# A change to a kernel

A Trainium2 kernel in raw Bass. Each change is traced through the code before it is run; then its result is given, and at the end why.

## The inputs

From the reference program:

~~~python
D_MODEL = 1024
BATCH = 1
SEQ = 512
DEPTH = 1
NSA_HEADS = 16
NSA_KV_GROUPS = 2
NSA_HEADS_PER_GROUP = NSA_HEADS // NSA_KV_GROUPS
NSA_HEAD_DIM = 64
CMP_BLOCK = 32
CMP_STRIDE = 16
CMP_HIDDEN = 256
SLC_BLOCK = 64
SLC_TOPN = 16
WINDOW = 512
Q_BLOCK = 128
ROPE_THETA = 500000.0
ROPE_DIM = NSA_HEAD_DIM // 4
FORCED_SCORE = 1.0e4
RET_HEADS = 8
RET_KEY_DIM = 64
RET_VAL_DIM = 128
RET_CHUNK = 128
RET_ROPE_THETA = 10000.0
D_FF = 2816
EPS = 1e-6
GN_EPS = 1e-5
NEG_INF = -1e30
NSA_Q_W = NSA_HEADS * NSA_HEAD_DIM
NSA_KV_W = NSA_KV_GROUPS * NSA_HEAD_DIM
NSA_GATE_W = 3 * NSA_HEADS
RET_QK_W = RET_HEADS * RET_KEY_DIM
RET_V_W = RET_HEADS * RET_VAL_DIM
IN_WIDTHS = (NSA_Q_W, NSA_KV_W, NSA_KV_W, NSA_KV_W, NSA_KV_W, NSA_KV_W, NSA_KV_W,
             NSA_GATE_W, RET_QK_W, RET_QK_W, RET_V_W, RET_V_W, 2 * D_MODEL)
D_IN = sum(IN_WIDTHS)
CHUNK = 64
SB_HEADS = 8
SB_HEAD_DIM = 64
SB_WIDTH = SB_HEADS * SB_HEAD_DIM
DA_HEADS = 4
DA_HEAD_DIM = 64
N_SUB = 3
NEG = -1e30
def setup_inputs(seed=0):
    out = dict(first_inputs(seed))
    for name, value in second_inputs(seed + 1).items():
        if name != "x":
            out[name + "_2"] = value
    return out
def setup_inputs(seed=0):
    import zlib
    import numpy as np
    out = dict(_drawn_inputs(seed))
    spreads = {}
    factors = {'ffn1_norm': 5.087,
     'mix_norm': 3.817,
     'cmp_pos_emb': 15.469,
     'ret_gn_gain': 22.806,
     'ffn2_norm': 19.424,
     'final_norm': 7.937,
     'b_ada_2': 3.785,
     'da_lambda_q1_2': 64.0,
     'da_lambda_k1_2': 64.0,
     'da_subln_2': 19.064,
     'norm_pre_2': 4.032,
     'norm_post_2': 4.082,
     'da_lambda_q2_2': 8.0,
     'da_lambda_k2_2': 7.623}
    for name, (base, spread) in spreads.items():
        noise = np.random.default_rng([zlib.crc32(name.encode()), seed]).standard_normal(out[name].shape)
        drawn = base * np.exp(spread * noise) if base else spread * noise
        out[name] = __import__('jax').numpy.asarray(drawn.astype(out[name].dtype))
    for name, factor in factors.items():
        out[name] = (out[name] * factor).astype(out[name].dtype)
    return out
~~~

## The kernel

This version passes the check below. Parts that the changes do not touch are left out, as marked.

~~~python
from contextlib import ExitStack, contextmanager
import numpy as np
import concourse.bass as bass
from concourse import mybir
F32 = mybir.dt.float32
F32R = mybir.dt.float32r
BF16 = mybir.dt.bfloat16
ALU = mybir.AluOpType
ACT = mybir.ActivationFunctionType
AX = mybir.AxisListType
P = 128
T = 512
TB = T // P
D = 1024
KD = D // P
FF = 2816
KF = FF // P
EPS = 1e-6
GN_EPS = 1e-5
DH = 64
SCALE = DH ** -0.5
N_CMP = (T - 32) // 16 + 1
UNIT = 1024
RING = 4
LOOKAHEAD = 3
LAMBDA_INIT = 0.8 - 0.6 * 1.0
ADA = 9 * D
ADA_CHUNK = ADA // 8
DOWN_TILES = (8, 8, KF - 16)
VG_W = 2 * P + 48
NEG = -1.0e30
SPANS = {0: (0, T), 1: (T, T - P), 3: (2 * T - P, P), 2: (2 * T, T - 2 * P)}
SPAN_ORDER = (0, 1, 3, 2)
START = 256
class Mark:
    def __init__(self, eng, base, offset, loop):
        self.eng, self.base, self.offset, self.loop = eng, base, offset, loop
class Loop:
    def __init__(self, start, per, names):
        self.start, self.per, self.names, self.i, self.n, self.open = start, per, names, None, 0, True
class Counts:
    def __init__(self, nc, sems, learned):
        self.nc, self.sems, self.count = nc, sems, {e: START for e in sems}
        self.pending, self.seen = {}, {}
        self.learned, self.k, self.loop_now, self.tail = learned, 0, None, None
    def mark(self, eng, instr, name=None):
        instr.then_inc(self.sems[eng], 1)
        self.count[eng] += 1
        lp = self.loop_now
        if lp is None:
            return Mark(eng, self.count[eng], 0, None)
        off = self.count[eng] - lp.start[eng]
        if name:
            lp.names[name] = (eng, off)
        return Mark(eng, lp.start[eng], off, lp)
    def wait(self, on, *marks):
        for m in marks:
            if m is None:
                continue
            if m.loop is None:
                self.need(on, m.eng, None, m.base)
            elif m.loop.open:
                self.need(on, m.eng, m.loop, m.base + m.offset)
            else:
                self.need(on, m.eng, None, m.base + (m.loop.n - 1) * m.loop.per[m.eng] + m.offset)
    def wait_last_turn(self, on, *names):
        lp = self.loop_now or self.tail
        for name in names:
            if lp is None or name not in lp.names:
                continue
            eng, off = lp.names[name]
            if lp.open:
                self.need(on, eng, lp, lp.start[eng] + off - lp.per[eng])
            else:
                self.need(on, eng, None, lp.start[eng] + (lp.n - 1) * lp.per[eng] + off)
    def need(self, on, eng, loop, value):
        mine = (on.engine, eng, loop)
        if self.seen.get(mine, -1) < value:
            self.pending.setdefault(on.engine, {})[mine] = value
            self.seen[mine] = value
    def flush_all(self):
        for on in (self.nc.tensor, self.nc.scalar, self.nc.vector, self.nc.gpsimd, self.nc.sync):
            self.ready(on)
    def ready(self, on):
        for (_, eng, loop), value in self.pending.pop(on.engine, {}).items():
            on.wait_ge(self.sems[eng], value if loop is None else loop.i * loop.per[eng] + value)
        return on
    @contextmanager
    def loop(self, n):
        key = self.k
        self.k += 1
        known = self.learned.get(key)
        per = known[0] if known else {e: 1 for e in self.sems}
        lp = Loop(dict(self.count), per, dict(known[1]) if known else {})
        lp.n = n
        self.loop_now = lp
        before = dict(self.seen)
# ... lines 98 to 106 left out
        if known:
            assert took == per
        self.learned[key] = (took, lp.names)
        for e in self.sems:
            self.count[e] = lp.start[e] + n * took[e]
def stream_plan():
    ffn_up, ffn_down = ([UNIT] * 4, KF // 2), ([w * P for w in DOWN_TILES] * 4, 2)
    plan = [
        ("a.ffn1.up", *ffn_up), ("a.ffn1.down", *ffn_down),
        ("a.in.fm", [UNIT] * 4, 5), ("a.in.vg", [2 * VG_W] * 4, 1), ("a.in.vr", [UNIT] * 4, 2),
        ("a.cmp", [UNIT] * 8, 1), ("a.in.gr", [UNIT] * 4, 2),
        ("a.merge", [UNIT] * 4, 8), ("a.out", [UNIT] * 4, 2),
        ("a.ffn2.up", *ffn_up), ("a.ffn2.down", *ffn_down),
        ("b.ffn1.up", *ffn_up), ("b.ffn1.down", *ffn_down),
        ("b.in.fm", [UNIT] * 4, 4), ("b.in.tm", [UNIT] * 4, 2),
        ("b.merge", [UNIT] * 12, 2), ("b.out", [UNIT] * 4, 2),
        ("b.ffn2.up", *ffn_up), ("b.ffn2.down", *ffn_down),
    ]
    out, unit, off = {}, 0, 0
    for name, widths, n in plan:
        out[name] = dict(widths=widths, n=n, unit=unit, off=off)
        unit += len(widths) * n
        off += P * sum(widths) * n
    return out, unit, off
class Builder:
    tensor = property(lambda self: self.c.ready(self.nc.tensor))
    vector = property(lambda self: self.c.ready(self.nc.vector))
    scalar = property(lambda self: self.c.ready(self.nc.scalar))
    gpsimd = property(lambda self: self.c.ready(self.nc.gpsimd))
    def __init__(self, nc, dram, out, learned, stack):
        self.nc, self.dram, self.out = nc, dram, out
        self.plan, self.n_units, _ = stream_plan()
        self.stack = stack
        sem = lambda name: stack.enter_context(nc.semaphore(name))
        self.c = Counts(nc, {e: sem("done_" + e) for e in ("pe", "act", "dve", "pool")}, learned)
        self.landed = [sem(f"unit_landed{r}") for r in range(RING)]
        self.hi_done, self.lo_done = sem("unit_hi"), sem("unit_lo")
        self.used = sem("unit_used")
        self.const_sem, self.ada_sem = sem("const_landed"), [sem(f"ada_landed{k}") for k in range(4)]
# ... lines 146 to 150 left out
    def at(self, name, shape, dtype, offset):
        size = int(np.prod(shape[1:])) * (2 if dtype == BF16 else 4)
        return self.nc.alloc_sbuf_tensor_at(name, list(shape), dtype, offset=offset), offset + size
    def place(self, offset, *specs):
        got = []
        for name, shape, dtype in specs:
            t, offset = self.at(name, shape, dtype, offset)
            offset = (offset + 31) // 32 * 32
            got.append(t)
        assert offset <= self.nc.sbuf_usable_end, (specs[0][0], offset)
        return got, offset
    def pe(self, ins, name=None):
        return self.c.mark("pe", ins, name)
    def act(self, ins, name=None):
        return self.c.mark("act", ins, name)
    def dve(self, ins, name=None):
        return self.c.mark("dve", ins, name)
    def pool(self, ins, name=None):
        return self.c.mark("pool", ins, name)
    def wait(self, on, *marks):
        self.c.wait(on, *marks)
    def barrier(self):
        nc = self.nc
        engs = [("pe", nc.tensor), ("act", nc.scalar), ("dve", nc.vector), ("pool", nc.gpsimd)]
        marks = [self.c.mark(n, e.drain()) for n, e in engs]
        for _, e in engs:
            self.wait(e, *marks)
        self.last_barrier = marks
    def load_units(self, name, i):
        nc, ph = self.nc, self.plan[name]
        turn = sum(ph["widths"])
        off = 0
        for u, w in enumerate(ph["widths"]):
            g = ph["unit"] + u
            if i is None:
                start = ph["off"] + P * off
                nc.sync.wait_ge(self.lo_done, g + 1)
                src = self.dram["wstream"][bass.ds(start, P * w)]
            else:
                start = i * (P * turn) + (ph["off"] + P * off)
                nc.sync.wait_ge(self.lo_done, i * len(ph["widths"]) + (g + 1))
                src = self.dram["wstream"][bass.ds(start, P * w)]
            nc.sync.dma_start(self.raw[:, g % RING, 0:w], src.rearrange("(p n) -> p n", p=P)
                              ).then_inc(self.landed[g % RING], 16)
            off += w
    def split_unit(self, name, u, i):
        nc, ph = self.nc, self.plan[name]
        g, per = ph["unit"] + u, len(ph["widths"])
        s = g % RING
        at = (lambda v: v) if i is None else (lambda v: i * per + v)
        nc.scalar.wait_ge(self.landed[s], 16 * (g // RING + 1) if i is None
                          else i * (16 * (per // RING)) + 16 * (g // RING + 1))
        nc.scalar.wait_ge(self.used, at(g + 1))
        self.scalar.activation(self.split[:, s, 0, :], self.raw[:, s, :], ACT.Copy
                             ).then_inc(self.hi_done, 1)
        nc.gpsimd.wait_ge(self.hi_done, at(g + 1))
        self.gpsimd.tensor_tensor(self.split[:, s, 1, :], self.raw[:, s, :],
                                self.split[:, s, 0, :].bitcast(F32), ALU.subtract
                                ).then_inc(self.lo_done, 1)
    def three_passes(self, out, w_at, x_hi, x_lo, slot, first, last, weight_moves=False):
        w_hi, w_lo = self.split[:, slot, 0, w_at], self.split[:, slot, 1, w_at]
        for k, (w, x) in enumerate(((w_hi, x_hi), (w_hi, x_lo), (w_lo, x_hi))):
            lhs, rhs = (x, w) if weight_moves else (w, x)
            mm = self.tensor.matmul(out, lhs, rhs, start=first and k == 0, stop=last and k == 2)
        return mm
    def unit_ready(self, name, u, i):
        g, per = self.plan[name]["unit"] + u, len(self.plan[name]["widths"])
        self.nc.tensor.wait_ge(self.lo_done, RING + g + 1 if i is None else i * per + (RING + g + 1))
        return g % RING
    def unit_result(self, on, name, u, i):
        g, per = self.plan[name]["unit"] + u, len(self.plan[name]["widths"])
        on.wait_ge(self.used, RING + g + 1 if i is None else i * per + (RING + g + 1))
    def phase(self, name, compute, evacuate):
        ph = self.plan[name]
        per, n = len(ph["widths"]), ph["n"]
        final = ph["unit"] + per * n == self.n_units
        def turn(i, ahead):
            self.load_units(name, i)
            for u in range(per):
                slot = self.unit_ready(name, u, i)
                compute(u, i, slot).then_inc(self.used, 1)
                if u < ahead:
                    self.split_unit(name, u + LOOKAHEAD, i)
                evacuate(u, i)
        self.c.tail = None
        if final:
            with self.c.loop(n - 1) as i:
                turn(i, per)
            self.peeled = n - 1
            ph2 = dict(ph, unit=ph["unit"] + per * (n - 1), off=ph["off"] + P * sum(ph["widths"]) * (n - 1), n=1)
            self.plan[name] = ph2
            turn(None, per - LOOKAHEAD)
            self.plan[name] = ph
        elif n == 1:
            turn(None, per)
        else:
            with self.c.loop(n) as i:
                turn(i, per)
        self.c.tail = None
    def load_table(self, tile, src):
        self.scalar.dma_start(tile, src).then_inc(self.table_sem, 16)
        self.tables += 16
    def tables_here(self, *engines):
        for e in engines:
            e.wait_ge(self.table_sem, self.tables)
    def square_into_ssq(self, src, idx, after=()):
        nc, c, slot = self.nc, self.c, idx % 2
# ... lines 258 to 268 left out
    def clear_ssq(self):
        self.ssq_last = self.dve(self.vector.memset(self.ssq[:, :], 0.0))
# ... lines 271 to 296 left out
    def split_pair(self, dst_hi, dst_lo, src, after):
        nc = self.nc
        self.wait(nc.scalar, after)
        h = self.act(self.scalar.activation(dst_hi, src, ACT.Copy))
        self.wait(nc.vector, h)
        return self.dve(self.vector.tensor_tensor(dst_lo, src, dst_hi.bitcast(F32), ALU.subtract))
    def normed_to_hs(self, gain, shift=None):
# ... lines 304 to 306 left out
        for k in range(KD):
# ... lines 308 to 310 left out
            m = self.dve(self.vector.scalar_tensor_tensor(tmp, self.x[:, k, :], gain[:, k:k + 1], r,
                                                        ALU.mult, ALU.mult))
            if shift is not None:
                self.wait(nc.vector, m)
                m = self.dve(self.vector.tensor_scalar(tmp, tmp, shift[:, k:k + 1], None, ALU.add))
            last[s] = self.split_pair(self.hs[:, 0, k, :], self.hs[:, 1, k, :], tmp, m)
    def ffn(self, pre, residual):
        nc, c = self.nc, self.c
        def up(u, i, slot):
            if u % 2 == 0:
                c.wait_last_turn(nc.tensor, f"silu{u // 2}")
            else:
                c.wait_last_turn(nc.tensor, f"mul{u // 2}")
            for k in range(KD):
                mm = self.three_passes(self.ps[:, u, :], slice(k * P, (k + 1) * P), self.hs[:, 0, k, :],
                                       self.hs[:, 1, k, :], slot, k == 0, k == KD - 1)
            return mm
        nc.scalar.preload_act_table(ACT.Silu)
        silu = {}
        def up_evac(u, i):
# ... lines 331 to 343 left out
            self.wait(nc.scalar, m)
            h = self.act(self.scalar.activation(self.a_s[:, 0, ft, :], self.tmp[:, 2 + f, :], ACT.Copy))
            self.wait(nc.vector, h)
            self.dve(self.vector.tensor_tensor(self.a_s[:, 1, ft, :], self.tmp[:, 2 + f, :],
                                             self.a_s[:, 0, ft, :].bitcast(F32), ALU.subtract), f"lo{f}")
        self.phase(pre + ".up", up, up_evac)
        self.barrier()
        def down(u, i, slot):
            mt, part = u // 3, u % 3
            if part == 0:
                c.wait_last_turn(nc.tensor, f"resid{mt}")
            k0 = sum(DOWN_TILES[:part])
            for k in range(DOWN_TILES[part]):
                mm = self.three_passes(self.ps[:, mt, :], slice(k * P, (k + 1) * P),
                                       self.a_s[:, 0, k0 + k, :], self.a_s[:, 1, k0 + k, :], slot,
                                       k0 + k == 0, k0 + k == KF - 1)
            return mm
        def down_evac(u, i):
            if u % 3 == 2:
                self.unit_result(nc.vector, pre + ".down", u, i)
                residual(u // 3, i, 4)
        self.clear_ssq()
        self.phase(pre + ".down", down, down_evac)
        self.barrier()
    def add_residual(self, scale):
        nc = self.nc
        def residual(mt, i, per_turn):
            k = mt if i is None else i * per_turn + mt
            if i is None:
                k = self.peeled * per_turn + mt
            m = self.dve(self.vector.scalar_tensor_tensor(self.x[:, k, :], self.ps[:, mt, :], scale,
                                                        self.x[:, k, :], ALU.mult, ALU.add), f"resid{mt}")
            self.square_into_ssq(self.x[:, k, :], mt, after=(m,))
        return residual
    def keep_output(self):
        nc = self.nc
        def residual(mt, i, per_turn):
            k = (self.peeled * per_turn + mt) if i is None else i * per_turn + mt
            m = self.dve(self.vector.tensor_copy(self.y[:, k, :], self.ps[:, mt, :]), f"resid{mt}")
            self.square_into_ssq(self.y[:, k, :], mt, after=(m,))
        return residual
    def post_norm_residual(self, coef):
        nc = self.nc
        r = self.rstd_rows()
        done = []
        for k in range(KD):
            s = k % 2
            m = self.dve(self.vector.scalar_tensor_tensor(self.y[:, k, :], self.y[:, k, :],
                                                        coef[:, k:k + 1], r, ALU.mult, ALU.mult))
            self.wait(nc.vector, m)
            done.append(self.dve(self.vector.tensor_tensor(self.x[:, k, :], self.x[:, k, :],
                                                         self.y[:, k, :], ALU.add)))
        self.clear_ssq()
        for k in range(KD):
            self.square_into_ssq(self.x[:, k, :], k % 2, after=(done[k],))
    def fm_tile(self, u, slot, bank, src, k_from=0, k_n=KD):
        for k in range(k_n):
            mm = self.three_passes(self.ps[:, bank, :], slice((k_from + k) * P, (k_from + k + 1) * P),
                                   src[0][:, k, :], src[1][:, k, :], slot, k == 0, k == k_n - 1)
        return mm
    def fm_project(self, name, dst, func=ACT.Copy, hook=None):
        nc, c = self.nc, self.c
        def compute(u, i, slot):
            c.wait_last_turn(nc.tensor, f"evac{u}")
            return self.fm_tile(u, slot, u, self.h_parts)
        def evac(u, i):
            t = i * 4 + u
            if u % 2 == 0 or func != ACT.Copy:
                self.unit_result(nc.scalar, name, u, i)
                self.act(self.scalar.activation(dst[:, t, :], self.ps[:, u, :], func), f"evac{u}")
            else:
                self.unit_result(nc.vector, name, u, i)
                self.dve(self.vector.tensor_copy(dst[:, t, :], self.ps[:, u, :]), f"evac{u}")
            if hook:
                hook(u, i)
        self.phase(name, compute, evac)
    def tm_project(self, name, parts, width, hook=None):
        nc, c = self.nc, self.c
        in_loop = self.plan[name]["n"] > 1
        def compute(u, i, slot):
            if u == 0 and in_loop:
                c.wait_last_turn(nc.tensor, "tm_act", "tm_dve")
            for kk in range(2):
                k = 2 * u + kk
                for b in range(TB):
                    mm = self.three_passes(self.ps[:, 4 + b, 0:width], slice(kk * width, (kk + 1) * width),
                                           self.hs[:, 0, k, b * P:(b + 1) * P],
                                           self.hs[:, 1, k, b * P:(b + 1) * P], slot,
                                           k == 0, k == KD - 1, weight_moves=True)
            return mm
        def evac(u, i):
            if u == 3:
                self.unit_result(nc.scalar, name, u, i)
                self.unit_result(nc.vector, name, u, i)
                for b in range(TB):
                    for dst, src in parts(b, i, self.ps[:, 4 + b, 0:width]):
                        if b % 2 == 0:
                            self.act(self.scalar.activation(dst, src, ACT.Copy), "tm_act")
                        else:
                            self.dve(self.vector.tensor_copy(dst, src), "tm_dve")
            if hook:
                hook(u, i)
        self.phase(name, compute, evac)
    def ada_chunk(self, chunk, u, i, turn_name):
        nc, c = self.nc, self.c
        for kk in range(2):
            k = 2 * u + kk
            slot = 2 * (u % 2) + kk
            n_before = (chunk * 4 + u) if i is None else i * 4 + (chunk * 4 + u)
            nc.sync.wait_ge(self.ada_free, n_before + 1)
            start = (chunk * KD + k) * P * ADA_CHUNK
            start = start if i is None else i * (KD * P * ADA_CHUNK) + start
            nc.sync.dma_start(self.ada_w[:, slot, :], self.dram["w_ada"][bass.ds(start, P * ADA_CHUNK)]
                              .rearrange("(p n) -> p n", p=P)).then_inc(self.ada_sem[slot], 16)
            landed = 16 * ((chunk * 4 + u) // 2 + 1)
            nc.vector.wait_ge(self.ada_sem[slot], landed if i is None else i * 32 + landed)
            if k == 0:
                if i is not None:
                    c.wait_last_turn(nc.vector, "ada_sum")
                elif self.ada_sum is not None:
                    self.wait(nc.vector, self.ada_sum)
                m = self.dve(self.vector.tensor_scalar(self.ada_acc[:, :], self.ada_w[:, slot, :],
                                                     self.c_silu[:, 0:1], None, ALU.mult))
            else:
                self.wait(nc.vector, self.ada_prev)
                m = self.dve(self.vector.scalar_tensor_tensor(self.ada_acc[:, :], self.ada_w[:, slot, :],
                                                            self.c_silu[:, k:k + 1], self.ada_acc[:, :],
                                                            ALU.mult, ALU.add))
            self.ada_prev = m
        self.wait(nc.vector, m)
        self.vector.sem_inc(self.ada_free, 1)
        if u == 3:
            self.wait(nc.tensor, m)
            if i is not None:
                c.wait_last_turn(nc.tensor, "ada_out")
            elif self.ada_out is not None:
                self.wait(nc.tensor, self.ada_out)
            nine = ADA_CHUNK // P
            for t in range(nine):
                mm = self.tensor.matmul(self.ps[:, self.ada_bank, t:t + 1], self.ada_acc[:, t * P:(t + 1) * P],
                                      self.ones[:, 0:1], start=True, stop=True)
            m = self.pe(mm, "ada_sum")
            self.ada_sum = m
            self.wait(nc.vector, m)
            cols = (bass.ds(chunk * nine, nine) if i is None
                    else bass.ds(i * nine + chunk * nine, nine))
            self.ada_out = self.dve(self.vector.tensor_tensor(self.mod[:, cols], self.ps[:, self.ada_bank, 0:nine],
                                                            self.b_ada[:, cols], ALU.add), "ada_out")
    def rope(self, out, x, perm, cos, sin, bank, scratch, n=T, free=(), after=()):
        nc = self.nc
        self.wait(nc.tensor, *after, *free)
        m = self.pe(self.tensor.matmul(self.ps[:, bank, 0:n], perm, x, start=True, stop=True))
        self.wait(nc.vector, *after, *free)
        a = self.dve(self.vector.tensor_tensor(scratch[:, 0:n], x, cos, ALU.mult))
        self.wait(nc.vector, m, a)
        b = self.dve(self.vector.tensor_tensor(out, self.ps[:, bank, 0:n], sin, ALU.mult))
        self.wait(nc.vector, a, b)
        return self.dve(self.vector.tensor_tensor(out, out, scratch[:, 0:n], ALU.add))
    def pieces(self, n, score, prob, v_rows, v_width, take):
        nc, c = self.nc, self.c
        probs, turned, taken, evacs = {}, {}, {}, {}
        def keys(s):
            return (s % TB + 1) * P
        for step in range(n + 2):
# ... lines 508 to 516 left out
            if 0 <= step - 1 < n:
                s, bank = step - 1, 2 + (step - 1) % 2
                self.wait(nc.tensor, probs[s])
                if s < 2:
                    c.wait_last_turn(nc.tensor, f"evac{n - 2 + s}")
                else:
                    self.wait(nc.tensor, evacs[s - 2])
# ... lines 524 to 531 left out
                else:
                    self.wait(eng, self.pv_mark[s % 2])
                src, dst = self.ps[:, bank, 0:keys(s)], self.pt[:, s % 2, 0:keys(s)]
                evacs[s] = (self.act(self.scalar.activation(dst, src, ACT.Copy), f"evac{s}") if s % 2 == 0
                            else self.dve(self.vector.tensor_copy(dst, src), f"evac{s}"))
            if 0 <= step - 2 < n or (step == n + 1):
                for s in ([step - 2] if step <= n else [n - 1]):
# ... lines 539 to 557 left out
    def softmax(self, s, src, keys, free, free_name, scale, name):
        nc, c = self.nc, self.c
        mx, nb = self.small[:, s:s + 1], self.small[:, 16 + s:17 + s]
        m = self.dve(self.vector.tensor_reduce(mx, src, AX.X, ALU.max))
        self.wait(nc.vector, m)
        m = self.dve(self.vector.tensor_scalar(nb, mx, -scale, None, ALU.mult))
        self.wait(nc.scalar, m, free)
        if free_name:
            c.wait_last_turn(nc.scalar, free_name)
            c.wait_last_turn(nc.scalar, f"take{s}")
        return self.act(self.scalar.activation(self.pb[:, s % 2, 0:keys], src, ACT.Exp, bias=nb, scale=scale,
                                             accum_out=self.sums[:, s:s + 1]), name)
    def turn_back(self, src, bank, after):
        nc = self.nc
        self.wait(nc.tensor, *after)
        for b in range(TB):
            mm = self.tensor.transpose(self.ps[:, bank, b * P:(b + 1) * P], src[:, b, :], self.ident[:, :])
        return self.pe(mm, "turned_back")
# ... lines 576 to 663 left out
    def gate_retention(self, ret_hi, ret_lo, att_hi, att_lo):
        nc, c = self.nc, self.c
        def compute(u, i, slot):
            c.wait_last_turn(nc.tensor, f"silu{u}")
            return self.fm_tile(u, slot, u, self.h_parts)
        def evac(u, i):
            t, g = i * 4 + u, self.tmp[:, u, :]
            self.unit_result(nc.scalar, "a.in.gr", u, i)
# ... lines 672 to 707 left out
    def shifted(self, tok, par):
        ap = tok[:, par:par + 1]
        return bass.AP(ap.tensor, ap.offset, [ap.ap[0], [2, 16], [16, N_CMP]])
    def compress(self):
        nc = self.nc
        def compute(u, i, slot):
            kv, part = u // 4, u % 4
            for jj in range(4):
                j = part * 4 + jj
                for hf in range(2):
                    mm = self.three_passes(self.ps[:, 2 * kv + hf, 0:2 * N_CMP],
                                           slice(jj * 256 + hf * P, jj * 256 + (hf + 1) * P),
                                           self.cxs[:, 0, kv, j, :], self.cxs[:, 1, kv, j, :], slot,
                                           j == 0, j == 15)
            return mm
        def evac(u, i):
            if u == 7:
                self.unit_result(nc.scalar, "a.cmp", u, i)
# ... lines 726 to 752 left out
    def named(self, name, mark):
        self.recent[name] = mark
        if self.c.loop_now is not None:
            self.c.loop_now.names[name] = (mark.eng, mark.offset)
        return mark
    def after(self, on, *names):
        for name in names:
            if name in self.recent:
                self.wait(on, self.recent[name])
            else:
                self.c.wait_last_turn(on, name)
    def span(self, first, block):
        off, n = SPANS[block]
        return self.ps[:, first + off // T, off % T:off % T + n]
    def split_q(self, src, z, ready, scale=None):
# ... lines 768 to 779 left out
    def split_k(self, src, hi, lo, ready):
        nc = self.nc
        self.wait(nc.scalar, ready)
        for r in range(2):
            own, other = slice(64 * r, 64 * r + 64), slice(64 - 64 * r, 128 - 64 * r)
            m = self.act(self.scalar.activation(hi[own, r, :], src[own, :], ACT.Copy))
            self.act(self.scalar.activation(hi[other, r, :], src[own, :], ACT.Copy))
            self.wait(nc.vector, m)
            last = self.dve(self.vector.tensor_tensor(lo[own, :], src[own, :], hi[own, r, :].bitcast(F32),
                                                      ALU.subtract))
        return last
# ... lines 791 to 810 left out
    def max_parts(self, heads):
        nc = self.nc
        n = heads * TB
        self.after(nc.vector, "max_read", "max_turned")
        m = self.dve(self.vector.tensor_scalar(self.max_hl[:, 0, 0:n], self.small[:, 0:n], -1.0, None, ALU.mult))
        self.wait(nc.vector, m)
        return self.named("max_split", self.dve(self.vector.scalar_tensor_tensor(
            self.max_hl[:, 1, 0:n], self.small[:, 0:n], -1.0, self.max_hl[:, 0, 0:n].bitcast(F32), ALU.mult,
            ALU.subtract)))
    def max_rows(self, heads, psum):
        nc = self.nc
        rows = 2 * heads * TB
        self.after(nc.tensor, "max_split", "max_rows_made", "bank7_read")
        m = self.named("max_turned", self.pe(self.tensor.matmul(
            psum[0:rows, :], self.max_hl[:, :, 0:heads * TB], self.ident_r[:, :], start=True, stop=True)))
        self.wait(nc.vector, m)
        self.after(nc.vector, "k_scored")
        return self.named("bank7_read", self.named("max_rows_made", self.dve(self.vector.tensor_tensor(
            self.max_row[0:rows, :].rearrange("p (b n) -> p b n", b=TB),
            psum[0:rows, :].unsqueeze(1).to_broadcast([rows, TB, P]),
            self.block_rows[0:rows, :].rearrange("p (b n) -> p b n", b=TB), ALU.mult))))
# ... lines 832 to 852 left out
    def times_v(self, head, v_rows, out_of):
        nc = self.nc
        self.after(nc.tensor, f"prob{head % 2}", "pv_read")
        for qb in range(TB):
            for kb in range(qb + 1):
                off = SPANS[kb][0] + (qb - kb) * P
                mm = self.tensor.matmul(out_of(qb), self.prob[:, head % 2, off:off + P], v_rows(kb),
                                        start=kb == 0, stop=kb == qb)
        return self.named(f"pv{head % 2}", self.pe(mm))
# ... lines 862 to 882 left out
        def causal(out, transposed, n):
            if transposed:
                return self.tensor.matmul(out[:, 0:P], self.causal_bf[:, :], self.ident_bf[:, :], start=False, stop=True)
            return self.tensor.matmul(out[:, n - P:n], self.ident_bf[:, :], self.causal_bf[:, :], start=False, stop=True)
        def k_of(h):
            g, kind = heads[h]
            return self.k_hi[:, 2 * kind + g, :], self.k_lo[:, kind, :]
# ... lines 890 to 946 left out
        def cmp_turn():
            self.after(nc.tensor, "cmp_gated", "bank7_read")
            for h in range(2):
                mm = self.tensor.transpose(self.ps[:, 7, h * P:(h + 1) * P], self.pc[:, 4 * h:4 * h + 4, :]
                                           .rearrange("p a n -> p (a n)"), self.ident[:, :])
            t = self.named("cmp_turned", self.pe(mm))
            self.wait(nc.scalar, t)
            self.after(nc.scalar, "cmp_done")
            self.named("bank7_read", self.act(self.scalar.activation(self.pct[:, :], self.ps[:, 7, 0:2 * P], ACT.Copy)))
        def cmp_out(z):
            self.after(nc.tensor, "bank7_read")
            for b in range(TB):
                mm = self.tensor.matmul(self.ps[:, 7, b * P:(b + 1) * P], self.pct[:, b // 2 * P:(b // 2 + 1) * P],
                                        self.vc[:, b % 2, :], start=True, stop=True)
            t = self.named("cmp_done", self.pe(mm))
            self.wait(nc.scalar, t)
            self.after(nc.scalar, f"out{z}_turned")
            self.named(f"out{z}_started", self.named("bank7_read", self.act(self.scalar.activation(
                self.o_slot[:, z, :, :].rearrange("p b n -> p (b n)"), self.ps[:, 7, :], ACT.Copy))))
# ... lines 966 to 981 left out
        def v_of(h):
            g, kind = heads[h]
            at = (2 * kind + g) * (DH + 1)
            return lambda kb: self.vg[:, kb, :, :].rearrange("p h d -> p (h d)")[:, at:at + P]
        def pv(h, z):
            self.times_v(h, v_of(h), lambda qb: pv_out[:, qb, :])
            take(h, z)
# ... lines 989 to 1030 left out
    def split_qk(self, tile, q_at, k_at, z):
        nc = self.nc
        self.split_q(self.p2[:, tile + q_at, :], z, None, SCALE)
        self.after(nc.scalar, f"q{z}_used")
        self.after(nc.vector, f"q{z}_used")
        self.named(f"k{z}_ready", self.split_k(self.p2[:, tile + k_at, :], self.k_hi[:, 2 * z:2 * z + 2, :],
                                               self.k_lo[:, z, :], None))
# ... lines 1038 to 1044 left out
        def scores(z, r, par):
            self.after(nc.tensor, f"q{z}_ready", f"k{z}_ready", f"exp{par}")
            return {a: self.named(f"q{z}_used", self.pe(score(z, r, par, a, True))) for a in SPAN_ORDER}
        def score(z, r, par, a, stop):
            own = slice(64 * r, 64 * r + 64)
            out, q, k = self.span(3 * par, a), slice(a * P, T), slice(a * P, (a + 1) * P)
            self.tensor.matmul(out, self.k_hi[:, 2 * z + r, k], self.q_parts[:, z, r, q], start=True, stop=False)
            self.tensor.matmul(out, self.k_lo[own, z, k], self.q_parts[own, z, r, q], start=False, stop=False)
            return self.tensor.matmul(out[:, 0:P], self.strict_bf[:, :], self.ident_bf[:, :], start=False, stop=stop)
# ... lines 1054 to 1109 left out
        def fetch_v(tile, z):
            self.after(nc.gpsimd, f"v{z}_used", "v_fetched")
            self.named("v_fetched", self.named(f"v{z}_ready", self.pool(self.gpsimd.tensor_copy(
                self.v_slot[:, z, :, :], self.v2[:, :, tile, 0:P]))))
# ... lines 1114 to 1143 left out
        def ready(tile, z):
            self.split_qk(tile, 12, 8, z)
            self.named(f"slope{z}_ready", self.dve(self.vector.tensor_scalar(
                self.slope[:, z, :], self.ident[:, :], self.slopes[:, bass.ds(tile, 1)], None, ALU.mult)))
        def alibi(z):
            def bias(out, transposed, n):
                rhs = self.distance[:, 1, 0:n] if transposed else self.distance[:, 0, T - n:T]
                return self.tensor.matmul(out, self.slope[:, z, :], rhs, start=False, stop=True)
            return bias
        def maxima(r, z):
            self.after(nc.tensor, f"slope{z}_ready", f"k{z}_ready")
            self.max_scores(r, z, r, self.k_hi[:, 2 * z + r, :], self.k_lo[:, z, :], alibi(z))
        def probs(r, z):
            self.prob_scores(r, 2, z, r, self.k_hi[:, 2 * z + r, :], self.k_lo[:, z, :], alibi(z))
# ... lines 1158 to 1228 left out
    def merge(self, name, first, second, k_n):
        nc, c = self.nc, self.c
        per_tile = 4 if k_n == KD else 3
        def compute(u, i, slot):
            part = u % per_tile
            in_turn = u // per_tile
            if part < 2:
                if in_turn == 0:
                    c.wait_last_turn(nc.tensor, f"sig{part}")
                else:
                    self.wait(nc.tensor, self.sig[part])
                return self.fm_tile(u, slot, part, self.h_parts)
            for z in ((part - 2,) if per_tile == 4 else (0, 1)):
                if in_turn == 0:
                    c.wait_last_turn(nc.tensor, f"mul{z}")
                else:
                    self.wait(nc.tensor, self.mul[z])
                mm = self.fm_tile(u, slot, 2 + z, (first, second)[z], 0 if per_tile == 4 else z * k_n, k_n)
            return mm
        nc.scalar.preload_act_table(ACT.Sigmoid)
        self.sig, self.mul, self.mix = {}, {}, None
        def evac(u, i):
            part, in_turn = u % per_tile, u // per_tile
            if part < 2:
# ... lines 1253 to 1267 left out
                turn_tiles = len(self.plan[name]["widths"]) // per_tile
# ... lines 1269 to 1272 left out
        for k in range(KD):
            m = self.act(self.scalar.activation(self.hs[:, 0, k, :], self.mixed[:, k, :], ACT.Copy))
            self.wait(nc.vector, m)
            m = self.dve(self.vector.tensor_tensor(self.hs[:, 1, k, :], self.mixed[:, k, :],
                                                 self.hs[:, 0, k, :].bitcast(F32), ALU.subtract))
        self.barrier()
    def project_out(self, name, residual):
        nc, c = self.nc, self.c
        def compute(u, i, slot):
            c.wait_last_turn(nc.tensor, f"resid{u}")
            return self.fm_tile(u, slot, u, self.h_parts)
        def evac(u, i):
            self.unit_result(nc.vector, name, u, i)
            residual(u, i, 4)
        self.clear_ssq()
        self.phase(name, compute, evac)
        self.barrier()
    def build(self):
        nc = self.nc
        place = self.place
        start = (nc.sbuf_base + 63) // 64 * 64
        (self.x, self.hs, self.raw, self.split), o = place(
            start, ("x", [P, KD, T], F32), ("hs", [P, 2, KD, T], F32R), ("raw_ring", [P, RING, UNIT], F32),
            ("split_ring", [P, RING, 2, UNIT], F32R))
        (self.ones, self.ident, self.ident_bf, self.causal_bf, self.strict_bf, self.vecs, self.coef,
         self.mod, self.b_ada, self.c_silu, self.small, self.sums, self.tiny, self.neg_lam, self.lam,
# ... lines 1299 to 1310 left out
        self.ps = self.stack.enter_context(nc.psum_tensor("ps", [P, 8, T], F32))
        self.decay_sem = self.stack.enter_context(nc.semaphore("decay_landed"))
        self.ssq_last, self.sq_read, self.pv_mark, self.ada_sum, self.ada_out = None, [None, None], {}, None, None
        d = self.dram
        loads = [(self.x[:, :, :], d["x_t"].rearrange("(k p) t -> p k t", p=P)),
                 (self.ident[:, :], d["ident"]), (self.vecs[:, :, :], d["vecs"]),
                 (self.b_ada[:, :], d["b_ada"]), (self.c_silu[:, :], d["c"]),
                 (self.lam[:, 0:4, :].rearrange("p a n -> p (a n)"), d["lam"].unsqueeze(0).to_broadcast([P, 256]))]
        masks = [(self.causal_bf, d["causal"]), (self.strict_bf, d["strict"])]
        for dst, src in loads:
            nc.sync.dma_start(dst, src).then_inc(self.const_sem, 16)
        for k, (dst, src) in enumerate(masks):
            nc.sync.dma_start(self.tmp[:, k, 0:P], src).then_inc(self.const_sem, 16)
        landed = 16 * (len(loads) + len(masks))
        for n, e in (("pe", nc.tensor), ("act", nc.scalar), ("dve", nc.vector), ("pool", nc.gpsimd)):
            e.sem_inc(self.c.sems[n], START)
            e.wait_ge(self.const_sem, landed)
        self.gpsimd.sem_inc(self.lo_done, RING)
        self.tensor.sem_inc(self.used, RING)
        self.dve(self.vector.memset(self.ones[:, :], 1.0))
        self.dve(self.vector.tensor_copy(self.ident_bf[:, :], self.ident[:, :]))
# ... lines 1332 to 1343 left out
        for u in range(LOOKAHEAD):
            self.split_unit("a.ffn1.up", u, None)
        vec = lambda k: self.vecs[:, k, :]
        self.clear_ssq()
        for k in range(KD):
            self.square_into_ssq(self.x[:, k, :], k % 2)
        self.normed_to_hs(vec(0))
        self.barrier()
        self.ffn("a.ffn1", self.add_residual(0.5))
        self.normed_to_hs(vec(1))
        self.barrier()
        (pqr, self.vg, self.gates, self.vr, self.ada_w, self.ada_acc), _ = place(
            region, ("pqr", [P, 20, T], F32), ("vg", [P, TB, 5, DH + 1], F32), ("gates", [P, TB, 54], F32),
            ("vr", [P, TB, D], F32), ("ada_w", [P, 4, ADA_CHUNK], F32), ("ada_acc", [P, ADA_CHUNK], F32))
        after_vg = region + 20 * T * 4 + TB * (5 * (DH + 1) + 54) * 4 + 32 & ~31
        after_vr = after_vg + TB * D * 4
        self.pq, self.pr = pqr[:, 0:12, :], pqr[:, 12:20, :]
        self.ada_bank = 4
        self.vector.sem_inc(self.ada_free, 2)
        self.fm_project("a.in.fm", pqr, hook=lambda u, i: self.ada_chunk(0, u, i, None))
        self.barrier()
        self.ada_bank, self.ada_sum, self.ada_out = 0, None, None
        self.dve(self.vector.memset(self.vg[:, :, :, DH:DH + 1], 1.0))
        self.dve(self.vector.memset(self.vg[:, :, 4, 0:DH], 0.0))
        m = self.dve(self.vector.memset(self.gates[:, :, :], 0.0))
        self.wait(nc.scalar, m)
        self.wait(nc.vector, m)
        self.tm_project("a.in.vg", lambda b, i, src: (
            (self.vg[:, b, 0:4, 0:DH], src[:, 0:2 * P].rearrange("p (h d) -> p h d", d=DH)),
            (self.gates[:, b, 0:48], src[:, 2 * P:VG_W])), VG_W, hook=lambda u, i: self.ada_chunk(5, u, i, None))
        self.barrier()
        self.tm_project("a.in.vr", lambda b, i, src: ((self.vr[:, b, bass.ds(i * 512, 512)], src),), 512, hook=lambda u, i: self.ada_chunk(6, u, i, None))
        self.barrier()
        (cos, sin, perm, self.decay, self.sd), _ = place(
            after_vr, ("cos_r", [P, T], F32), ("sin_r", [P, T], F32), ("perm_r", [P, P], F32),
            ("decay", [P, 2, T], F32), ("decayed", [P, TB, T], F32))
        self.q_slot, self.k_slot, self.scratch = (self.tmp[:, j, :] for j in range(3))
        self.o_slot = self.tmp[:, 3, :].rearrange("p (b n) -> p b n", b=TB)
        self.gn_gain = self.vecs[:, 2, :]
        self.rope_r = (cos, sin, perm)
        for t, n in ((cos, "cos_r"), (sin, "sin_r"), (perm, "perm_r")):
            self.load_table(t[:, :], d[n])
        self.tables_here(nc.tensor, nc.vector)
        self.retention()
        self.barrier()
        (cos, sin, perm, self.cmp_cos, self.cmp_sin, self.cmp_bias, self.cmp_mask, self.kc_raw, self.kc, self.vc,
         self.pc, self.pct), behind = place(
            after_vg, ("cos_n", [P, T], F32), ("sin_n", [P, T], F32), ("perm_n", [P, P], F32),
            ("cmp_cos", [P, 32], F32), ("cmp_sin", [P, 32], F32), ("cmp_bias", [P, 8, 32], F32),
            ("cmp_mask", [P, 8, 32], F32), ("kc_raw", [P, N_CMP], F32), ("kc", [P, N_CMP], F32),
# ... lines 1394 to 1405 left out
        self.compress()
        self.act(self.scalar.activation(self.gates[:, :, :], self.gates[:, :, :], ACT.Sigmoid))
        self.barrier()
        (self.prob, self.scratch, self.q_rope), end = place(
# ... lines 1410 to 1446 left out
        for k in range(KD):
            self.square_into_ssq(self.x[:, k, :], k % 2)
        shift = lambda s: self.mod[:, 3 * s * KD:(3 * s + 1) * KD]
        self.normed_to_hs(self.coef[:, 0, :], shift(0))
        self.barrier()
# ... lines 1452 to 1458 left out
        self.dve(self.vector.memset(self.v2[:, :, :, P:P + 1], 1.0))
        self.fm_project("b.in.fm", self.p2)
        self.barrier()
        self.tm_project("b.in.tm", lambda b, i, src: (
            (self.v2[:, b, bass.ds(i * 4, 4), 0:P], src.rearrange("p (h d) -> p h d", d=P)),), 512)
        self.barrier()
        (self.prob,), end = place(squares, ("prob_b", [P, 2, 5 * T // 2], F32))
        assert end <= region
        (self.q_parts, self.k_hi, self.k_lo), parts = place(
            behind, ("q_parts_b", [P, 2, 2, T], F32R), ("k_hi_b", [P, 4, T], F32R), ("k_lo_b", [P, 2, T], F32R))
# ... lines 1469 to 1509 left out
        for k in range(KD):
# ... lines 1511 to 1513 left out
            m = self.dve(self.vector.tensor_tensor(self.x[:, k, :], self.x[:, k, :], self.y[:, k, :], ALU.add))
            self.wait(nc.sync, m)
            self.c.ready(nc.sync).dma_start(self.out[k * P:(k + 1) * P, :], self.x[:, k, :]).then_inc(self.out_sem, 16)
        nc.sync.wait_ge(self.out_sem, 16 * KD)
def program(nc, dram, out, learned):
    with ExitStack() as stack:
        b = Builder(nc, dram, out, learned, stack)
        b.build()
# ... lines 1522 to 1524 left out
    def rope_table(rot, theta, pos):
        half, d = rot // 2, p % DH
        freqs = f(theta) ** (-(np.arange(half, dtype=f) * f(2.0) / f(rot)))
        ang = pos.astype(f)[None, :] * freqs[d % half][:, None]
        inside = (d < rot)[:, None]
        cos = np.where(inside, np.cos(ang), f(1)).astype(f)
        sin = np.where(inside, np.where((d < half)[:, None], -np.sin(ang), np.sin(ang)), f(0)).astype(f)
        src = np.where(d < half, p + half, np.where(d < rot, p - half, p))
        perm = np.zeros((P, P), f)
        perm[src, p] = 1
        return cos, sin, perm
# ... lines 1536 to 1567 left out
def tiles(w):
    k, m = w.shape
    return w.reshape(k // P, P, m // P, P).transpose(2, 1, 0, 3)
def lay_out(a):
    split = np.cumsum([1024, 128, 128, 128, 128, 128, 128, 48, 512, 512, 1024, 1024, 2048])
    q, kc, vc, ks, vs, kw, vw, ga, qr, kr, vr, gr, gm = np.split(a["w_in"][0], split[:-1], axis=1)
    parts = []
    add = lambda x: parts.append(np.ascontiguousarray(x).reshape(-1))
    def ffn(gate, up, down):
        g, u = tiles(gate), tiles(up)
        add(np.stack([g, u], axis=1))
        for m in tiles(down):
            k = 0
            for n in DOWN_TILES:
                add(m[:, k:k + n, :])
                k += n
    def token_major(w):
        add(w.reshape(4, 2, P, w.shape[1]).transpose(0, 2, 1, 3))
# ... lines 1586 to 1628 left out
def kernel(**inputs):
# ... lines 1630 to 1635 left out
    for _ in range(2):
        nc = bacc.Bacc("TRN2", target_bir_lowering=False, num_devices=1)
        dram = {n[3:]: nc.dram_tensor(n, v.shape, mybir.dt.from_np(v.dtype), kind="ExternalInput").ap()
                for n, v in arrays.items()}
        out = nc.dram_tensor("out_t", (D, T), F32, kind="ExternalOutput").ap()
# ... lines 1641 to 1644 left out
~~~

## The check

Each version is built for the chip and then run in the instruction-level simulator with its race detector on. The run must end, and the outputs must be finite and agree with the reference within bounds. A version can fail by a data race, a semaphore race, a deadlock, NaN or inf, wrong values, a read of memory that it has not written, or a refusal by the build. The simulator fills memory that was never written with NaN and refuses most reads of bytes that still belong to an earlier tile.

## Change 1, to the kernel above

~~~diff
--- before.py
+++ after.py
@@ -176,23 +176,18 @@
         for _, e in engs:
             self.wait(e, *marks)
         self.last_barrier = marks
-    def load_units(self, name, i):
+    def load_unit(self, name, u, i):
         nc, ph = self.nc, self.plan[name]
-        turn = sum(ph["widths"])
-        off = 0
-        for u, w in enumerate(ph["widths"]):
-            g = ph["unit"] + u
-            if i is None:
-                start = ph["off"] + P * off
-                nc.sync.wait_ge(self.lo_done, g + 1)
-                src = self.dram["wstream"][bass.ds(start, P * w)]
-            else:
-                start = i * (P * turn) + (ph["off"] + P * off)
-                nc.sync.wait_ge(self.lo_done, i * len(ph["widths"]) + (g + 1))
-                src = self.dram["wstream"][bass.ds(start, P * w)]
-            nc.sync.dma_start(self.raw[:, g % RING, 0:w], src.rearrange("(p n) -> p n", p=P)
-                              ).then_inc(self.landed[g % RING], 16)
-            off += w
+        widths = ph["widths"]
+        g, w = ph["unit"] + u, widths[u]
+        start = ph["off"] + P * sum(widths[:u])
+        if i is None:
+            nc.sync.wait_ge(self.lo_done, g + 1)
+        else:
+            start = i * (P * sum(widths)) + start
+            nc.sync.wait_ge(self.lo_done, i * len(widths) + (g + 1))
+        nc.sync.dma_start(self.raw[:, g % RING, 0:w], self.dram["wstream"][bass.ds(start, P * w)]
+                          .rearrange("(p n) -> p n", p=P)).then_inc(self.landed[g % RING], 16)
     def split_unit(self, name, u, i):
         nc, ph = self.nc, self.plan[name]
         g, per = ph["unit"] + u, len(ph["widths"])
@@ -220,12 +215,17 @@
     def unit_result(self, on, name, u, i):
         g, per = self.plan[name]["unit"] + u, len(self.plan[name]["widths"])
         on.wait_ge(self.used, RING + g + 1 if i is None else i * per + (RING + g + 1))
-    def phase(self, name, compute, evacuate):
+    def phase(self, name, compute, evacuate, load_hook=None):
         ph = self.plan[name]
         per, n = len(ph["widths"]), ph["n"]
         final = ph["unit"] + per * n == self.n_units
         def turn(i, ahead):
-            self.load_units(name, i)
+            for u in range(per):
+                self.load_unit(name, u, i)
+                if load_hook and u > 0:
+                    load_hook(u - 1, i)
+            if load_hook:
+                load_hook(per - 1, i)
             for u in range(per):
                 slot = self.unit_ready(name, u, i)
                 compute(u, i, slot).then_inc(self.used, 1)
@@ -401,7 +401,7 @@
             mm = self.three_passes(self.ps[:, bank, :], slice((k_from + k) * P, (k_from + k + 1) * P),
                                    src[0][:, k, :], src[1][:, k, :], slot, k == 0, k == k_n - 1)
         return mm
-    def fm_project(self, name, dst, func=ACT.Copy, hook=None):
+    def fm_project(self, name, dst, func=ACT.Copy, hook=None, load_hook=None):
         nc, c = self.nc, self.c
         def compute(u, i, slot):
             c.wait_last_turn(nc.tensor, f"evac{u}")
@@ -416,8 +416,8 @@
                 self.dve(self.vector.tensor_copy(dst[:, t, :], self.ps[:, u, :]), f"evac{u}")
             if hook:
                 hook(u, i)
-        self.phase(name, compute, evac)
-    def tm_project(self, name, parts, width, hook=None):
+        self.phase(name, compute, evac, load_hook)
+    def tm_project(self, name, parts, width, hook=None, load_hook=None):
         nc, c = self.nc, self.c
         in_loop = self.plan[name]["n"] > 1
         def compute(u, i, slot):
@@ -443,18 +443,22 @@
                             self.dve(self.vector.tensor_copy(dst, src), "tm_dve")
             if hook:
                 hook(u, i)
-        self.phase(name, compute, evac)
-    def ada_chunk(self, chunk, u, i, turn_name):
-        nc, c = self.nc, self.c
+        self.phase(name, compute, evac, load_hook)
+    def ada_load(self, chunk, u, i):
+        nc = self.nc
         for kk in range(2):
-            k = 2 * u + kk
-            slot = 2 * (u % 2) + kk
+            k, slot = 2 * u + kk, 2 * (u % 2) + kk
             n_before = (chunk * 4 + u) if i is None else i * 4 + (chunk * 4 + u)
             nc.sync.wait_ge(self.ada_free, n_before + 1)
             start = (chunk * KD + k) * P * ADA_CHUNK
             start = start if i is None else i * (KD * P * ADA_CHUNK) + start
             nc.sync.dma_start(self.ada_w[:, slot, :], self.dram["w_ada"][bass.ds(start, P * ADA_CHUNK)]
                               .rearrange("(p n) -> p n", p=P)).then_inc(self.ada_sem[slot], 16)
+    def ada_chunk(self, chunk, u, i):
+        nc, c = self.nc, self.c
+        for kk in range(2):
+            k = 2 * u + kk
+            slot = 2 * (u % 2) + kk
             landed = 16 * ((chunk * 4 + u) // 2 + 1)
             nc.vector.wait_ge(self.ada_sem[slot], landed if i is None else i * 32 + landed)
             if k == 0:
@@ -1360,7 +1364,8 @@
         self.pq, self.pr = pqr[:, 0:12, :], pqr[:, 12:20, :]
         self.ada_bank = 4
         self.vector.sem_inc(self.ada_free, 2)
-        self.fm_project("a.in.fm", pqr, hook=lambda u, i: self.ada_chunk(0, u, i, None))
+        self.fm_project("a.in.fm", pqr, hook=lambda u, i: self.ada_chunk(0, u, i),
+                        load_hook=lambda u, i: self.ada_load(0, u, i))
         self.barrier()
         self.ada_bank, self.ada_sum, self.ada_out = 0, None, None
         self.dve(self.vector.memset(self.vg[:, :, :, DH:DH + 1], 1.0))
@@ -1370,9 +1375,11 @@
         self.wait(nc.vector, m)
         self.tm_project("a.in.vg", lambda b, i, src: (
             (self.vg[:, b, 0:4, 0:DH], src[:, 0:2 * P].rearrange("p (h d) -> p h d", d=DH)),
-            (self.gates[:, b, 0:48], src[:, 2 * P:VG_W])), VG_W, hook=lambda u, i: self.ada_chunk(5, u, i, None))
-        self.barrier()
-        self.tm_project("a.in.vr", lambda b, i, src: ((self.vr[:, b, bass.ds(i * 512, 512)], src),), 512, hook=lambda u, i: self.ada_chunk(6, u, i, None))
+            (self.gates[:, b, 0:48], src[:, 2 * P:VG_W])), VG_W, hook=lambda u, i: self.ada_chunk(5, u, i),
+                        load_hook=lambda u, i: self.ada_load(5, u, i))
+        self.barrier()
+        self.tm_project("a.in.vr", lambda b, i, src: ((self.vr[:, b, bass.ds(i * 512, 512)], src),), 512, hook=lambda u, i: self.ada_chunk(6, u, i),
+                        load_hook=lambda u, i: self.ada_load(6, u, i))
         self.barrier()
         (cos, sin, perm, self.decay, self.sd), _ = place(
             after_vr, ("cos_r", [P, T], F32), ("sin_r", [P, T], F32), ("perm_r", [P, P], F32),
~~~

### Trace

1. Hunks in order.
   - `load_units` becomes `load_unit(name, u, i)`, one unit per call. It touches `raw`, `wstream`, `lo_done` and `landed`.
   - `phase` gains `load_hook`. With it the sync queue carries L0, L1, A0, L2, A1, L3, A2, A3 for a 4-unit turn (L = weight unit, A = ada pair).
   - `fm_project` and `tm_project` pass `load_hook` through.
   - `ada_chunk` is cut in two. `ada_load` keeps the sync wait on `ada_free` and the DMA into `ada_w`; `ada_chunk` keeps the vector and PE work and drops `turn_name`.
   - The three calls (chunks 0, 5, 6) pass both hooks.
   - No shape, bank or tile changes.

2. Addresses of `load_unit`. The old start was `ph["off"] + P * off`, with `off` the running sum of widths. The new one is `ph["off"] + P * sum(widths[:u])`, plus `i * (P * sum(widths))` in a loop. For down, widths 1024, 1024, 768, u=2 gives P*2048 both ways. The waits are `g + 1` and `i * len(widths) + (g + 1)` as before. In the peeled final turn, `self.plan[name] = ph2` is set before `turn(None, ...)`, and `load_unit` reads the plan at call time, so it sees the shifted unit and offset. Addresses are equal.

3. Phases without a hook. The loop then emits L0..L(per-1) and nothing else, so the sync queue of the ffn, merge and out phases is unchanged.

4. Arithmetic of the ada pair. `ada_load` uses slot `2 * (u % 2) + kk` and waits for `ada_free >= n_before + 1`. The consumer waits for `16 * ((chunk * 4 + u) // 2 + 1)` plus `i * 32`. For chunk 0, u=2, i=0: slots 0 and 1, landed 32, the second DMA on each. Chunk 5, u=0: landed 16*11, after ten DMAs per slot in the five fm turns. Values agree with the split.

5. Reuse of `ada_w`. With `ada_free` at 2 plus the finished chunks, A(n) at `n + 1` requires chunks 0..n-2. A2 of the first turn needs 3, so chunk 0 must be finished. In `ada_chunk`, `self.wait(nc.vector, m)` precedes `self.vector.sem_inc(self.ada_free, 1)`, so the last read has completed. No overwrite of a pair still being read.

6. Could a middle fm turn i stall? A0 needs chunk 2 of turn i-1. That needs A2 of i-1 (earlier on sync) and the vector evacuation of unit 1 of i-1, which needs compute 1 and L1 of i-1, also earlier. L2 of turn i is wanted by scalar at u=3 of turn i-1, but chunk 2 of i-1 does not depend on scalar past that point. A1 of turn i needs chunk 3 of i-1, which needs compute 3 and so the split of unit 3 that scalar issued at u=0 of i-1. A3 of turn i needs chunk 1 of i, which needs compute 1 of i; its split was issued at u=2 of i-1. The steady state has no cycle.

7. First trip of `a.in.fm`: does sync meet a wait that the preceding phase must satisfy? Units: up has 4*11 = 44, so down is 44..67 and fm begins at 68. The down loop calls `turn(i, per)` with per=12, so `if u < ahead` always holds and `self.split_unit(name, u + LOOKAHEAD, i)` runs ahead. At i=1, u=9, 10, 11 the units split are 68, 69 and 70, that is fm units 0, 1, 2.

8. The wait at i=1, u=11: `split_unit` gets u=14, g=58, s=2, and `nc.scalar.wait_ge(self.landed[s], ...)` asks for 1*48 + 16*15 = 288 = 16*18. Only the load of unit 70 (70 % 4 = 2, 70 // 4 + 1 = 18) brings slot 2 to 288. So scalar, still inside the last down turn, waits on fm's L2.

9. Where does sync issue that L2? Its order is now L0 (68), L1 (69), A0, L2 (70). A0 executes `nc.sync.wait_ge(self.ada_free, n_before + 1)` with i=0, chunk=0, u=0, so it asks for 1. The sync queue cannot reach L2 before this wait passes. Formerly all four weight loads preceded any ada wait.

10. Who raises `ada_free` from 0? The printed line is `self.vector.sem_inc(self.ada_free, 2)`, placed just before `fm_project("a.in.fm", ...)`. The other increment is in `ada_chunk`, later still. Vector reaches that line after `self.ffn(...)` with its closing `self.barrier()`, then `normed_to_hs(vec(1))` and another `self.barrier()`.

11. Can vector get through without scalar? `barrier` marks a drain on pe, act, dve and pool and does `self.wait(e, *marks)` for each of these, the act mark included. The pending wait is flushed by the next `self.vector` access, and `self.vector.sem_inc` is itself such an access. Scalar's drain stands behind the split of unit 70 in its in-order stream, so its increment cannot come while scalar sits at the `landed[2]` wait. Moreover `normed_to_hs` uses `split_pair`, whose vector op waits for a scalar activation.

12. The cycle: scalar waits for `landed[2] >= 288` (L2); L2 is behind A0 on sync; A0 waits for `ada_free >= 1`; vector gives that only after the barrier; the barrier needs scalar's drain. Gpsimd also waits on `hi_done` for unit 70. No schedule breaks it, since DMA speed plays no part. The hidden lines 146 to 150 stand where semaphores are created and cannot be read, but an increment of `ada_free` hidden elsewhere would make the printed initial 2 exceed the two buffer pairs that the counts of step 5 rely on.

13. Remaining places. At `a.in.vg`, A0 needs 21, that is 19 finished chunks; chunk 18 is u=2 of the last fm turn and runs before fm's barrier, while L2 of vg is wanted by scalar at u=3 of that turn. A1 needs chunk 19, before L3, which is wanted only inside vg. No cycle there. `a.in.vr` A0 needs 25, chunk 22, by the same pattern.

14. Weighing: addresses, counts and buffer reuse hold, and the steady turns run. The entry into `a.in.fm` holds a certain circular wait, met before any ada data moves. The forecast is a hang at the end of the first ffn1 down phase.

Verdict before the run: it deadlocks (chance of passing: 3 in 100).

### Result

The version deadlocked.

~~~text
DeadlockException: Deadlock detected!
simulate(): machine quiescent with 6 timeline(s) still parked — deadlock:
  Core 0: DVE waits for ACT, ACT waits for SP, SP waits for DVE.
  The program has branches, so an instruction said to be still to come may never run.
  Core 0: DVE is stuck at I-1291 (RegisterAlu, just before kernel.py:265): done_act (Sem101) is 329 and must be >= 330. ACT I-871 (Activation, kernel.py:261) adds 1 on each pass of its loop, and ACT is stuck in that loop at I-1256; 384 more instructions would add to it.
  Core 0: ACT is stuck at I-1256 (RegisterAlu, just before kernel.py:199): unit_landed2 (Sem106) is 272 and must be >= 288. SP I-1470 (DMACopy, kernel.py:189) would add 16, but comes 6 instructions after I-13622, where SP is stuck; 28 more instructions would add to it.
  Core 0: SP is stuck at I-13622 (FusedRegOps, just before kernel.py:455): ada_slot_free (Sem116) is 0 and must be >= 1. DVE I-1399 (EventSemaphore, just after kernel.py:302) would add 2, but comes 31 instructions after I-1291, where DVE is stuck; 12 more instructions would add to it.
  Core 0: PL is stuck at I-1262 (TensorTensor, kernel.py:202): unit_hi (Sem108) is 70 and must be >= 71. ACT I-769 (Activation, kernel.py:199) adds 1 on each pass of its loop, and ACT is stuck in that loop at I-1256; 124 more instructions would add to it.
  ... the rest is left out
~~~

## Trying a fix

Step 12 found this cycle: ACT holds `unit_landed2` at 272 of 288, SP holds `ada_slot_free` at 0 of 1, and DVE waits on `done_act`, 329 of 330. The message is cut. All `LOOKAHEAD` weight loads must precede A0; raising `ada_free` earlier could overwrite storage still in use.

~~~diff
--- before.py
+++ after.py
@@ -223,8 +223,9 @@
             for u in range(per):
                 self.load_unit(name, u, i)
-                if load_hook and u > 0:
-                    load_hook(u - 1, i)
+                if load_hook and u >= LOOKAHEAD - 1:
+                    load_hook(u - LOOKAHEAD + 1, i)
             if load_hook:
-                load_hook(per - 1, i)
+                for u in range(per - LOOKAHEAD + 1, per):
+                    load_hook(u, i)
             for u in range(per):
                 slot = self.unit_ready(name, u, i)
~~~

The order becomes L0, L1, L2, A0, L3, A1, A2, A3, so unit 70 lands without `ada_free`, and scalar can finish the down phase. L3 is wanted only inside fm, after the increment of 2. A2 and A3 need chunks 0 and 1, whose units were split a turn earlier. Entries to vg and vr follow the same order, and no count or address moves. The remaining risk is a dependency in left-out lines. Chance of passing: 93 in 100.

The patched version passed the check.

The run confirms that the patched version completes the check; it was not run on a chip. ACT and SP do not hold the two semaphores, as the try puts it: each waits for a count to rise. The patch removes the circle at the entry to `a.in.fm`; `phase` gives `a.in.vg` and `a.in.vr` the same order, though step 13 finds no cycle there. It gives up some interleaving: within a turn A0 alone now stands between weight loads, and A1 follows L3. That raising `ada_free` earlier could overwrite storage in use rests on left-out lines, and no run tested it.

## Why change 1 failed

The deciding rule comes from the code: with `LOOKAHEAD = 3`, a phase's first three weight units must be loadable before its predecessor ends. The kernel before the change issued all four weight loads first.

A chip should hang too (not run): the waits form a closed circle, and the Trainium skill names an unsatisfiable set of semaphore waits as a cause of hangs.

The trace in hindsight. The forecast was right. Steps 7 to 9 hold and decided it. Steps 10 to 12 hold vector back by the barrier; the message shows it stopping sooner, likely in the left-out lines of `square_into_ssq`, behind the same scalar wait, so the circle is the same. Step 12 could only argue against an increment of `ada_free` on hidden lines; the message settles that, with the semaphore at 0 and the vector's 2 still to come. Its claim on gpsimd is borne out: `unit_hi` is 70 and 71 is wanted. For steps 6 and 13, the failing order never got that far; the patched version ran with L2 ahead of A0.

To carry over. When loads guarded by another semaphore are interleaved into a prefetch queue, check at the phase entry that every load the preceding phase's lookahead needs is queued before the first wait that only the new phase's set-up can satisfy.
